# A change to a kernel

A Trainium2 kernel in raw Bass. Each change is traced through the code before it is run; then its result is given, and at the end why.

## The inputs

From the reference program:

~~~python
D_MODEL = 1024
BATCH = 1
SEQ = 128
DEPTH = 1
DEC_BATCH = 1
DEC_SEQ = 1024
PAST_LEN = 128
GRID_W = 64
RWKV_HEADS = 8
RWKV_HEAD_DIM = 64
RWKV_WIDTH = RWKV_HEADS * RWKV_HEAD_DIM
DECAY_LORA = 64
ICLR_LORA = 64
GATE_LORA = 128
N_DIRS = 2
FOURIER_GROUPS = 4
FOURIER_GROUP_DIM = 128
FOURIER_WIDTH = FOURIER_GROUPS * FOURIER_GROUP_DIM
N_BRANCHES = 2
D_FF = 2816
N_MOD = 9
NORM_EPS = 1e-6
GN_EPS = 64e-5
OFF_WD = 3 * RWKV_WIDTH
OFF_AD = OFF_WD + N_DIRS * DECAY_LORA
OFF_GD = OFF_AD + N_DIRS * ICLR_LORA
OFF_F = OFF_GD + GATE_LORA
OFF_GATE = OFF_F + FOURIER_WIDTH
PROJ_W = OFF_GATE + N_BRANCHES * D_MODEL
kernel_name = "hybrid_rwkv7_fnet_macaron_diffusion_step"
_drawn_inputs = setup_inputs
def setup_inputs(seed: int = 0) -> dict:
    key = jax.random.key(seed)
    ks = iter(jax.random.split(key, 40))
    nrm = lambda shape, s: jax.random.normal(next(ks), shape, jnp.float32) * s
    L, D = DEPTH, D_MODEL
    st_shape = (DEC_BATCH, DEPTH, RWKV_HEADS, RWKV_HEAD_DIM, RWKV_HEAD_DIM)
    conv = nrm((L, 3, 3 * RWKV_WIDTH), 0.2)
    conv = conv.at[:, 1].add(1.0)
    return {
        "x_prompt": nrm((BATCH, SEQ, D), 1.0),
        "x_sample": nrm((DEC_BATCH, DEC_SEQ, D), 1.0),
        "state_rwkv_fwd": nrm(st_shape, 0.5),
        "state_rwkv_bwd": nrm(st_shape, 0.5),
        "c": nrm((DEC_BATCH, D), 1.0),
        "c_ctx": nrm((D,), 1.0),
        "ada_w": nrm((L, D, N_MOD * D), 0.5 * D ** -0.5),
        "ada_b": nrm((L, N_MOD * D), 0.01),
        "norm_w": 1.0 + nrm((L, 3, D), 0.02),
        "ffn1_w13": nrm((L, D, 2 * D_FF), D ** -0.5),
        "ffn1_w2": nrm((L, D_FF, D), D_FF ** -0.5),
        "ffn2_w13": nrm((L, D, 2 * D_FF), D ** -0.5),
        "ffn2_w2": nrm((L, D_FF, D), D_FF ** -0.5),
        "w_in": nrm((L, D, PROJ_W), D ** -0.5),
        "gate_b": nrm((L, N_BRANCHES, D), 0.1),
        "conv_rkv": conv,
        "w0": nrm((L, N_DIRS, RWKV_WIDTH), 2.0) - 2.0,
        "w_up": nrm((L, N_DIRS, DECAY_LORA, RWKV_WIDTH), 0.5 * DECAY_LORA ** -0.5),
        "a0": nrm((L, N_DIRS, RWKV_WIDTH), 0.5),
        "a_up": nrm((L, N_DIRS, ICLR_LORA, RWKV_WIDTH), 0.5 * ICLR_LORA ** -0.5),
        "g_up": nrm((L, GATE_LORA, RWKV_WIDTH), GATE_LORA ** -0.5),
        "k_k": 0.85 + nrm((L, RWKV_WIDTH), 0.1),
        "k_a": 1.0 + nrm((L, RWKV_WIDTH), 0.1),
        "r_k": nrm((L, RWKV_HEADS, RWKV_HEAD_DIM), 0.1),
        "lnx_w": 1.0 + nrm((L, RWKV_WIDTH), 0.02),
        "lnx_b": nrm((L, RWKV_WIDTH), 0.02),
        "w_o_rwkv": nrm((L, RWKV_WIDTH, D), RWKV_WIDTH ** -0.5),
        "w_fourier": nrm((L, FOURIER_WIDTH, D), FOURIER_WIDTH ** -0.5),
        "w_out": nrm((L, D, D), D ** -0.5),
        "final_norm": 1.0 + nrm((D,), 0.02),
    }
def setup_inputs(seed=0):
    import zlib
    import numpy as np
    out = dict(_drawn_inputs(seed))
    spreads = {}
    factors = {'state_rwkv_fwd': 8.0,
     'state_rwkv_bwd': 8.0,
     'gate_b': 7.455,
     'lnx_w': 8.0,
     'lnx_b': 8.0,
     'final_norm': 2.932}
    for name, (base, spread) in spreads.items():
        noise = np.random.default_rng([zlib.crc32(name.encode()), seed]).standard_normal(out[name].shape)
        drawn = base * np.exp(spread * noise) if base else spread * noise
        out[name] = __import__('jax').numpy.asarray(drawn.astype(out[name].dtype))
    for name, factor in factors.items():
        out[name] = (out[name] * factor).astype(out[name].dtype)
    return out
~~~

## The kernel

This version passes the check below. Parts that the changes do not touch are left out, as marked.

~~~python
from contextlib import ExitStack, contextmanager
import numpy as np
import concourse.bass as bass
from concourse import mybir
ALU = mybir.AluOpType
ACT = mybir.ActivationFunctionType
F32 = mybir.dt.float32
F32R = mybir.dt.float32r
P = 128
D = 1024
KT = D // P
T_CTX = 128
T_LAT = 1024
T = T_CTX + T_LAT
CH = 384
NC = T // CH
F_TILES = 2816 // P
HEADS, HD = 8, 64
W = HEADS * HD
CT = W // P
CK = 64
FG, FD = 4, 128
LORA = 64
# ... lines 24 to 30 left out
GRID = 64
DFT_LEFT, DFT_EXTRA, DFT_W = 4096, 4608, 4616
PACK = {}
# ... lines 34 to 42 left out
class Kit:
# ... lines 44 to 54 left out
    def resident(self, name, shape, dt=F32):
        return self.ctx.enter_context(self.nc.sbuf_tensor(name, shape, dt))
# ... lines 57 to 98 left out
class Roots:
    SQ = 3
# ... lines 101 to 110 left out
    def given(self, eng, c, k):
        eng.wait_ge(self.prev.x_added, (self.prev.pairs - 1) * 24 + c * 8 + k + 1)
    def left(self, eng):
        eng.wait_ge(self.prev.up_done, self.prev.tiles * 3)
    def square(self, eng, owner, c, i):
# ... lines 116 to 121 left out
        out, src = self.sq[:, owner, n % self.SQ], self.at(self.kit.x, k, c)
        if owner == 0:
            ins = self.nc.scalar.activation(out, src, ACT.Square)
        else:
            ins = self.nc.gpsimd.tensor_tensor(out, src, src, ALU.mult)
        ins.then_inc(self.sq_ready[owner], 1)
    def stats(self, pe, c):
        pe.wait_ge(self.prev.g_ready, self.prev.pairs * 6)
# ... lines 130 to 145 left out
class Following(Roots):
# ... lines 147 to 176 left out
        engine = self.nc.vector if m % 2 else self.nc.gpsimd
# ... lines 178 to 231 left out
    def scalar(self, act, first_high):
        for i in range(4):
            self.square(act, 0, 0, i)
        act.wait_ge(self.prev.g_ready, self.prev.pairs * 6)
# ... lines 236 to 280 left out
class Opening:
# ... lines 282 to 288 left out
    def __init__(self, kit, ctx, scratch, tag):
        nc = kit.nc
        self.nc = nc
        with ExitStack() as before:
            self.first = before.enter_context(nc.sbuf_tensor("ada_first", [P, 2, 4, 2, D], F32))
            rows = before.enter_context(nc.sbuf_tensor("mod_rows", [P, 2, 2, D // 2], F32))
# ... lines 295 to 305 left out
        self.rows = [rows[:, 0], rows[:, 1], third]
# ... lines 307 to 316 left out
        self.S = {q: kit.sem(q) for q in names}
# ... lines 318 to 354 left out
    def turn(self, pe, i):
        pe.wait_ge(self.S["mod_rows_ready"], i * 2 + 2)
        for mt in range(KT):
            mm = self.nc.tensor.matmul(self.kit.banks[self.TURN_BANK[i]][:, 2 * mt:2 * mt + 2],
                                       self.rows[i][:, mt // 4, (mt % 4) * P:(mt % 4 + 1) * P], self.select[:],
# ... lines 360 to 390 left out
    def copy_rows(self, act, i, banks):
        for half in range(2):
            act.wait_ge(self.S["mod_rows_done"], 2 * i + half + 1)
            self.nc.scalar.activation(self.rows[i][:, half], self.kit.banks[banks[half]][:], ACT.Copy)\
                .then_inc(self.S["mod_rows_ready"], 1)
    def squares(self, owner, eng, c):
        mine = [m for m, (_, _, o) in enumerate(self.order) if o == owner]
        for i, m in enumerate(mine):
# ... lines 399 to 404 left out
            out, src = self.sq[:, owner, i % 2], self.at(self.kit.x, k, c)
            if owner == 0:
                ins = self.nc.scalar.activation(out, src, ACT.Square)
            elif owner == 1:
                ins = self.nc.vector.tensor_tensor(out, src, src, ALU.mult)
            else:
                ins = self.nc.gpsimd.tensor_tensor(out, src, src, ALU.mult)
            ins.then_inc(self.sq_ready[owner], 1)
    def scalar(self, act, split_weights):
        nc, kit, S = self.nc, self.kit, self.S
# ... lines 415 to 444 left out
        nc, kit, S = self.nc, self.kit, self.S
# ... lines 446 to 471 left out
    def add_section(self, dve, i):
        a = PACK["ada_b"][0]
        dve.wait_ge(self.S["mod_turned"], i + 1)
        self.nc.vector.tensor_tensor(self.kit.mod[:, i], self.kit.banks[self.TURN_BANK[i]][:, 0:2 * KT]
                                     .rearrange("p (m c) -> p m c", c=2),
                                     self.kit.vec[:, a + i * KT:a + (i + 1) * KT].rearrange("p (m c) -> p m c", c=1)
                                     .broadcast_to([P, KT, 2]), ALU.add).then_inc(self.S["section_added"], 1)
    def make_unit(self, dve, i, j):
        S = self.S
# ... lines 481 to 492 left out
    def add_units(self, dve, i):
        a = PACK["ada_b"][0]
        dve.wait_ge(self.S["unit_turned"], i * 3 - 3)
        group = slice(i + 2, i + 3) if isinstance(i, int) else bass.ds(i + 2, 1)
        out = self.kit.mod[:].rearrange("p s m c -> p (s m) c").rearrange("p (g x) c -> p g x c", x=6)[:, group]
        bias = self.kit.vec[:, a:a + 9 * KT].rearrange("p (g x c) -> p g x c", x=6, c=1)[:, group]
        self.nc.vector.tensor_tensor(out, self.kit.banks[7][:, self.AT:self.AT + 12]
                                     .rearrange("p (g x c) -> p g x c", g=1, c=2),
                                     bias.broadcast_to([P, 1, 6, 2]), ALU.add).then_inc(self.S["section_added"], 1)
# ... lines 502 to 525 left out
        nc, kit, S = self.nc, self.kit, self.S
# ... lines 527 to 556 left out
def hidden_stage(kit, tag, tiles, ku, w_up, w_down, norm, moving, combine, gate, prev=None):
# ... lines 558 to 570 left out
    pairs = tiles // 2
    part = Part()
    part.tiles, part.pairs, part.up_done, part.x_added, part.g_ready, part.w_ready = \
        tiles, pairs, up_done, x_added, g_ready, w_ready
    with ExitStack() as ctx:
# ... lines 576 to 607 left out
        def sync(sp):
# ... lines 609 to 624 left out
            if prev:
                sp.wait_ge(prev.x_added, prev.pairs * 24)
# ... lines 627 to 636 left out
        def scalar(act):
# ... lines 638 to 671 left out
            with act.Fori(1, pairs - 1) as i:
                pair(i)
            pair(pairs - 1, last=True)
# ... lines 675 to 683 left out
        def vector(dve):
# ... lines 685 to 736 left out
            else:
                with dve.Fori(1, pairs - 1) as i:
                    pair(i)
            pair(pairs - 1, last=True)
            part.follow.beside_vector(dve, lambda c, d: add_to_x(pairs - 1, c, d))
        def gpsimd(pool):
# ... lines 743 to 757 left out
            with pool.Fori(1, pairs) as i:
                pair(i)
        def tensor(pe):
            if norm_part:
                norm_part.tensor(pe)
            def up(i, par, c, early):
# ... lines 764 to 772 left out
                for j, q in enumerate("ab"):
                    hi, lo = moving[j]
                    for k in range(ku):
                        cols, toks = slice(k * P, (k + 1) * P), slice(c * CH, (c + 1) * CH)
                        for m, (w, v) in enumerate(((wlo, hi), (whi, lo), (whi, hi))):
                            mm = nc.tensor.matmul(kit.banks[2 * slot + j][:, 0:CH], w[q][:, par, cols],
# ... lines 779 to 781 left out
            def down(i, c, first=False, stats=None):
# ... lines 783 to 785 left out
                for d in range(KT):
                    if not (first and c == 0 and d < 4):
                        pe.wait_ge(x_added, i * 24 + (c * 8 + d - 3))
                    cols = slice(d * P, (d + 1) * P)
                    for par in range(2):
                        for m, (w, v) in enumerate(((wlo, g_hi), (whi, g_lo), (whi, g_hi))):
                            mm = nc.tensor.matmul(kit.banks[4 + d % 4][:, 0:CH], w["d"][:, par, cols], v[par][:, c],
# ... lines 793 to 815 left out
            else:
                with pe.Fori(1, pairs - 1) as i:
                    pair(i)
            pair(pairs - 1, last=True)
            down(pairs - 1, NC - 1, stats=1)
# ... lines 821 to 854 left out
def projection(kit, mix, x_saved, cst, kd_sum, streams, v_back, g_last, prev):
# ... lines 856 to 866 left out
    S = {q: kit.sem("wo_" + q) for q in names}
# ... lines 868 to 873 left out
    part = lambda c: slice(c * CH, (c + 1) * CH)
    made = lambda p, c: 2 * c + p + 1 if p < 2 else p * 3 + c + 1
    by_chunk = lambda v: v.rearrange("p (k t) -> p k t", t=CK)
# ... lines 877 to 881 left out
    with ExitStack() as ctx:
# ... lines 883 to 890 left out
        g_pad = buf("wo_g_pad", [P, 2, T // CK, CK + 1])
# ... lines 892 to 897 left out
        outs = lambda d: tuple(by_chunk(v) for v in (a_out[:], r_row, learn[:, d], keep[:, d]))\
            if d == 0 else (by_chunk(padded[:, 0, 0:T]), g_pad[:, 1, :, 1:CK + 1], by_chunk(learn[:, 1]), by_chunk(keep[:, 1]))
        bank = kit.banks
        def sync(sp):
# ... lines 902 to 904 left out
            sp.wait_ge(prev.x_added, prev.pairs * 24)
            for dst, src in ((cst.squares, "squares"), (lora_w, "lora_up")):
                sp.dma_start(dst[:], kit.dram[src]).then_inc(const_loaded, 16)
# ... lines 908 to 977 left out
        def scalar(act):
# ... lines 979 to 987 left out
            def learning(ct, d, c):
# ... lines 989 to 992 left out
                for m, (dst, name, ready) in enumerate(((rates[:, d], "w0", "lam_ready"), (learn[:, d], "a0", "a_ready"))):
                    act.wait_ge(S["lora_done"], 2 * n + m + 1)
                    src, bias = bank[6 + m], kit.col(name, d * CT + ct)
                    if d == 0:
                        ins = nc.scalar.activation(dst[:, part(c)], src[:, 0:CH], ACT.Sigmoid, bias=bias)
                    elif c == 0:
                        nc.scalar.activation(dst[:, T_CTX - 1::-1], src[:, 0:T_CTX], ACT.Sigmoid, bias=bias)
                        ins = nc.scalar.activation(dst[:, T - 1:T - 1 - (CH - T_CTX):-1], src[:, T_CTX:CH], ACT.Sigmoid,
                                                   bias=bias)
                    else:
                        top = T + T_CTX - 1 - c * CH
                        ins = nc.scalar.activation(dst[:, top:top - CH:-1], src[:, 0:CH], ACT.Sigmoid, bias=bias)
# ... lines 1005 to 1009 left out
            def powers(ct, d):
# ... lines 1011 to 1013 left out
                nc.scalar.activation(g_pad[:, d, :, 1:CK + 1], by_chunk(rates[:, d]), ACT.Exp, scale=-DECAY_SCALE)
                nc.scalar.activation(g_last[:, d, ct], by_chunk(rates[:, d])[:, :, CK - 1], ACT.Exp, scale=-DECAY_SCALE)\
# ... lines 1016 to 1026 left out
            for p in range(J_END):
# ... lines 1028 to 1033 left out
                for c in range(NC):
# ... lines 1035 to 1038 left out
                    src = bank[3 * par + c]
                    if q is not None:
                        for cond, a, b in segments(c):
                            at = c * CH + a + 1 + 2 * cond
                            ins = nc.scalar.activation(padded[:, par, at:at + b - a], src[:, a:b], ACT.Copy)
                    elif j in (J_WD, J_AD, J_GD):
                        func = {J_WD: ACT.Tanh, J_AD: ACT.Copy, J_GD: ACT.Sigmoid}[j]
                        ins = nc.scalar.activation(row[:, par, part(c)], src[:, 0:CH], func)
                    elif j < J_GATE:
                        a = T_CTX if c == 0 else 0
                        if c == 0:
                            nc.scalar.activation(row[:, par, 0:T_CTX], src[:, 0:T_CTX], ACT.Copy)
                        rows = slice((c * CH + a - T_CTX) // GRID, ((c + 1) * CH - T_CTX) // GRID)
                        ins = nc.scalar.activation(row[:, par, T_CTX:T].rearrange("p (h r c) -> p r h c", h=2, c=GRID // 2)
                                                   [:, rows], src[:, a:CH].rearrange("p (r h c) -> p r h c", h=2, c=GRID // 2),
                                                   ACT.Copy)
                    else:
                        ins = nc.scalar.activation(row[:, par, part(c)], src[:, 0:CH], ACT.Sigmoid,
# ... lines 1057 to 1094 left out
        def vector(dve):
# ... lines 1096 to 1138 left out
            def products(ct, d):
# ... lines 1140 to 1146 left out
                for at, to, v in met(d, kk[:, ct % 2]):
                    ins = nc.vector.tensor_tensor(a[:, at // CK:to // CK], by_chunk(v),
                                                  g_pad[:, d, at // CK:to // CK, 0:CK], ALU.mult)
# ... lines 1150 to 1152 left out
                for at, to, v in met(d, r_row):
                    ins = nc.vector.tensor_tensor(r[:, at // CK:to // CK], by_chunk(v),
                                                  g_pad[:, d, at // CK:to // CK, 1:CK + 1], ALU.mult)
# ... lines 1156 to 1161 left out
            def fold(p):
# ... lines 1163 to 1175 left out
                for half, src in ((left, apart), (right, together)):
                    nc.vector.tensor_copy(half.rearrange("p (k r) c -> p k r c", k=2)[:, :, 1:8, 0], src)\
# ... lines 1178 to 1238 left out
        def tensor(pe):
            norm.tensor(pe)
            def lora_up(ct, d, c):
# ... lines 1242 to 1247 left out
                for m, ready in enumerate(("lam_ready", "a_ready")):
                    pe.wait_ge(S[ready], n)
                    rows = slice(LORA * m, LORA * (m + 1))
                    nc.tensor.matmul(bank[6 + m][:, 0:CH], lora_w[rows, d, ct * P:(ct + 1) * P], lora[rows, d, part(c)],
                                     start=True, stop=True).then_inc(S["lora_done"], 1)
            def sums(kc, c):
                pe.wait_ge(S["kk_squared"], kc + 1)
                pe.wait_ge(S["lam_ready"], 6 * kc)
                pe.wait_ge(S["a_ready"], 6 * kc)
                if c == 2:
                    pe.wait_ge(S["kk_rooted"], kc * NC + 1)
                nc.tensor.matmul(bank[6 + c % 2][:, 0:CH], cst.pair_ones, sq[:, part(c)], start=True, stop=True)\
                    .then_inc(S["kk_summed"], 1)
            def product(p, c):
                par = p % 2
                if p == 0:
                    norm.wait_ready(pe, c)
                if c == 0:
                    pe.wait_ge(w_ready, p + 1)
                if p >= 2:
                    pe.wait_ge(evicted, p * 3 + c - 5)
                for k in range(KT):
                    cols, toks = slice(k * P, (k + 1) * P), part(c)
                    for m, (wt, v) in enumerate(((wlo, h_hi), (whi, h_lo), (whi, h_hi))):
                        mm = nc.tensor.matmul(bank[3 * par + c][:, 0:CH], wt[:, par, cols], v[:, k, toks],
                                              start=(k == 0 and m == 0), stop=(k == KT - 1 and m == 2))
                mm.then_inc(proj_done, 1)
            for c in range(NC):
                product(0, c)
                if c == 1:
                    pe.wait_ge(prev.x_added, prev.pairs * 24)
                product(1, c)
            for p in range(2, J_END):
                for c in range(NC):
                    ct, w = window(p)
                    if w == 0:
                        lora_up(ct, 1, c)
                    if w == 1:
                        lora_up(ct, 0, c)
                    if w == 2 and c < 2 and ct + 1 < CT:
                        sums(ct + 1, c)
                    if w == 3 and c == 1 and ct + 1 < CT:
                        sums(ct + 1, 2)
                    if p == W_AT - 1:
                        if c == 0:
                            pe.wait_ge(const_loaded, 32)
                            sums(0, 0)
                            sums(0, 1)
                        if c == 2:
                            sums(0, 2)
                    product(p, c)
    stage = Part()
# ... lines 1300 to 1307 stand in the diff
    AR, BKV, NKR = 6, 5, 5
    BL = 16
    names = ("masks_in", "preset", "states_in", "states_out", "am_done", "am_ready", "n_out", "n45_ready",
             "lane_step", "turned_block", "full6", "free6", "full7", "free7", "u_done", "u_act", "u_dve", "z_done",
             "z_ready", "zg_ready", "o_step", "o_done", "o_ready", "wa1_done", "wa1_out", "wy_done")
    S = {q: kit.sem("sc_" + q) for q in names}
    ar_loaded = [kit.sem(f"sc_ar_loaded{p}") for p in range(AR)]
    bkv_loaded = [kit.sem(f"sc_bkv_loaded{p}") for p in range(BKV)]
    x_out = [kit.sem(f"sc_x_out{p}") for p in range(2)]
    n_in = [kit.sem(f"sc_n_in{p}") for p in range(2)]
    x_in = [kit.sem(f"sc_x_in{p}") for p in range(2)]
    FILLS6, FILLS7 = ("q4", "x32", "q5", "x64"), ("a", "y32", "v", "k", "y", "b", "wa0")
    f6 = lambda n, q: n * len(FILLS6) + FILLS6.index(q) + 1
    f7 = lambda n, q: n * len(FILLS7) + FILLS7.index(q) + 1
    LANE = 17
    with ExitStack() as ctx:
        buf = lambda name, shape, dt=F32: ctx.enter_context(nc.sbuf_tensor("sc_" + name, shape, dt))
        masks = buf("masks", [P, MASK_W])
        ar = buf("ar", [P, AR, 2, CT, P])
        bkv = buf("bkv", [P, BKV, 3, CT, P])
        nkr = buf("nkr", [P, NKR, 2, CT, 2, 2, CK])
        n45 = buf("n45", [P, 2, 2, HEADS, CK])
        xy16 = buf("xy16", [P, 2, 2, HEADS, CK])
        q_plus, x_wide, y_wide = (buf(n, [P, HEADS, CK]) for n in ("q_plus", "x_wide", "y_wide"))
        a_tall = buf("a_tall", [P, CT, 2, HD])
        k_tall, b_tall, v_tall = (buf(n, [P, 2, CT, 2, HD]) for n in ("k_tall", "b_tall", "v_tall"))
        wa, u = buf("wa", [P, 2, CT, CK]), buf("u", [P, 2, CT, HD])
        lane_n, lane_x = buf("lane_n", [64, 2, BL * (BL + 1)]), buf("lane_x", [64, 2, 2, BL * (BL + 1)])
        prod, half_way = buf("prod", [64, 512]), buf("half_way", [64, 8, 8])
        z = buf("z", [P, 2, 2, CT, HD])
        zg = buf("zg", [P, 2, CT, HD])
        y = y_wide
        block = ctx.enter_context(nc.Block())
        bank = kit.banks
        live = lambda k: 0 <= k < NU
        half = lambda e: slice(64 * e, 64 * e + 64)
        z_of = lambda k: z[:, 0 if k < 2 else 1, k % 2]
        eights = lambda v: v.rearrange("p (h t) -> p h t", h=HEADS)
        slots = range(-4, NU + 1)
        def first_visit(k):
            s, d = divmod(k, 2)
            return d == 0 if s == 0 else s <= NTT // 2
        def place(k):
            s, d = divmod(k, 2)
            tau = (s if d == 0 or s == 0 else NTT - s) * P
            return o[:, :, tau:tau + P] if d == 0 else o[:, :, tau + P - 1:tau - 1 if tau else None:-1]
        diagonal = lambda v: v.rearrange("p (g r) -> p g r", g=2)[:, :, 0:8 * BL].rearrange(
            "p g (s t) -> p g s t", t=BL)[:, :, :, 0:8]
        matrix = lambda v: v[:, 0:BL * BL].rearrange("p (s t) -> p s t", t=BL)
        @block.sync
        def _(sp):
            sp.dma_start(masks[:], kit.dram["masks"]).then_inc(S["masks_in"], 16)
            def load_ar(k):
                at = slice(k // 2 * P, k // 2 * P + P)
# ... lines 1362 to 1364 left out
            def load_bkv(k):
                at = slice(k // 2 * P, k // 2 * P + P)
                for q, src in ((0, streams[k % 2, 2]), (1, streams[k % 2, 3]), (2, v_rows[k % 2])):
                    sp.dma_start(bkv[:, k % BKV, q], src[:, :, at].rearrange("c p t -> p c t"))\
# ... lines 1369 to 1373 left out
            for m in slots:
                k = m + 2
                if live(k):
                    sp.wait_ge(S["turned_block"], k + 1)
                    for c, w in ((0, 0), (0, 1), (1, None)):
                        lanes = lane_x[32 * c:32 * c + 32, k % 2]
                        if c == 0:
                            out, src = x_blocks[k, 1 - w, w], lanes[:, w, 0:BL * BL]
                        else:
                            out = x_blocks[k].rearrange("c w p f -> p (c w) f")[:, 0:4:3]
                            src = lanes[:, :, 0:BL * BL]
                        sp.dma_start(out, src).then_inc(x_out[k % 2], 16)
# ... lines 1386 to 1389 left out
                    load_ar(k)
                    if k >= BKV:
                        sp.wait_ge(S["full7"], f7(k - BKV, "b"))
                    load_bkv(k)
                k = m + 2
                if live(k):
                    sp.wait_ge(x_out[k % 2], 48 * (k // 2 + 1))
                    if k >= 2:
                        sp.wait_ge(S["full7"], f7(k - 2, "y32"))
                    for c in range(2):
                        for b in range(4):
                            at = 64 * c + BL * b
                            sp.dma_start(xy16[at:at + BL, k % 2, :, :, BL * b:BL * b + BL]
                                         .rearrange("s w h t -> s (w h) t"),
                                         x_blocks[k, c].rearrange("w (h b) (s t) -> b s (w h) t", b=4, t=BL)[b]
                                         ).then_inc(x_in[k % 2], 16)
                k = m + 4
                if live(k):
                    sp.wait_ge(S["am_ready"], 4 * k + 4)
                    for c in range(2):
                        for b in range(4):
                            at = 64 * c + BL * b
                            sp.dma_start(n_blocks[k, c, :, b].rearrange("h s t -> s h t"),
                                         nkr[at:at + BL, k % NKR, :, :, 0, 0, BL * b:BL * b + BL]
                                         .rearrange("s e c t -> s (e c) t")).then_inc(S["n_out"], 16)
                    sp.wait_ge(S["n_out"], 128 * (k + 1))
                    if k >= 2:
                        sp.wait_ge(S["lane_step"], LANE * (k - 1))
                    sp.dma_start(lane_n[:, k % 2, 0:BL * BL], n_blocks[k].rearrange("c h b s t -> (c h b) (s t)"))\
                        .then_inc(n_in[k % 2], 16)
                if m in (1, 2):
                    d = m - 1
                    sp.wait_ge(S["z_ready"], 2 * d + 2)
                    sp.dma_start(states_out[d], z[:, 0, d]).then_inc(S["states_out"], 16)
            sp.wait_ge(S["states_out"], 32)
        @block.gpsimd
        def _(pool):
            for p in range(2):
                nc.gpsimd.memset(z[:, 0, p], 0.0).then_inc(S["preset"], 1)
            nc.gpsimd.memset(lane_x[:], 0.0).then_inc(S["preset"], 1)
            nc.gpsimd.memset(xy16[:], 0.0).then_inc(S["preset"], 1)
            nc.gpsimd.memset(n45[:], 0.0).then_inc(S["preset"], 1)
            pool.wait_ge(S["preset"], 5)
            for p in range(2):
                nc.gpsimd.memset(lane_x[:, p, 0, 0:BL * (BL + 1):BL + 1], 1.0).then_inc(S["preset"], 1)
            pool.wait_ge(S["masks_in"], 16)
            pool.wait_ge(S["states_in"], 32)
            def grown(m, c):
                if m or c:
                    pool.wait_ge(S["z_ready"], 2 * m + (1 if c else -1))
# ... lines 1440 to 1448 stand in the diff
            copy = lambda out, src: nc.scalar.activation(out, src, ACT.Copy)
            act.wait_ge(S["preset"], 7)
            def turn_block(k):
                act.wait_ge(S["lane_step"], LANE * (k + 1))
                copy(matrix(lane_x[:, k % 2, 1]).rearrange("p t s -> p s t"), matrix(lane_x[:, k % 2, 0]))\
                    .then_inc(S["turned_block"], 1)
            def from6(n, q, out):
                act.wait_ge(S["full6"], f6(n, q))
                copy(out, bank[6][:]).then_inc(S["free6"], 1)
            def from7(n, q, out):
                act.wait_ge(S["full7"], f7(n, q))
                copy(out, bank[7][:]).then_inc(S["free7"], 1)
            def corrected(m, c):
# ... lines 1462 to 1477 stand in the diff
            tall = lambda v: v.rearrange("p c e i -> p (c e i)")
            for m in slots:
                n = m + 1
                if live(m - 1) and first_visit(m - 1):
                    outputs(m - 1)
                if live(m + 2):
                    turn_block(m + 2)
                if live(m):
# ... lines 1486 to 1493 stand in the diff
                if live(m):
                    corrected(m, 1)
# ... lines 1496 to 1503 stand in the diff
                    from7(n, "b", tall(b_tall[:, n % 2]))
                    for c in range(2):
                        act.wait_ge(*((S["full7"], f7(n, "wa0")), (S["wa1_done"], n + 1))[c])
                        copy(wa[:, c], bank[(7, 5)[c]][:, 0:CT * CK].rearrange("p (c t) -> p c t", c=CT))                            .then_inc(S[("free7", "wa1_out")[c]], 1)
        @block.vector
        def _(dve):
            tt = nc.vector.tensor_tensor
            dve.wait_ge(S["masks_in"], 16)
            dve.wait_ge(S["preset"], 7)
            def outputs(k):
                dve.wait_ge(S["o_done"], k + 1)
                tt(place(k), bank[3][:].rearrange("p (c t) -> p c t", c=CT), place(k), ALU.add).then_inc(S["o_ready"], 1)
            def plus_one(n, q):
                dve.wait_ge(S["full6"], f6(n, q))
                tt(q_plus[:], eights(bank[6][:]), masks[:, M_EYE].rearrange("p (h t) -> p h t", h=1)
                   .broadcast_to([P, HEADS, CK]), ALU.add).then_inc(S["free6"], 1)
            def corrected(m, c):
                dve.wait_ge(S["u_done"], 2 * m + c + 1)
                nc.vector.tensor_copy(u[half(c), 1], bank[1][half(c), 0:CT * HD].rearrange("p (c i) -> p c i", c=CT))\
                    .then_inc(S["u_dve"], 1)
            def masked(k, r, e):
                dve.wait_ge(S["am_done"], 2 * k + r + 1)
                tt(nkr[:, k % NKR, e, 2 * r:2 * r + 2].rearrange("p c q m t -> p (c q) (m t)"),
                   bank[4 + e][:].rearrange("p (x f) -> p x f", x=4),
                   masks[:, M_WITHIN].rearrange("p (x f) -> p x f", x=1).broadcast_to([P, 4, 2 * CK]),
                   ALU.mult).then_inc(S["am_ready"], 1)
            def state(m, c):
                dve.wait_ge(S["z_done"], 2 * m + c + 1)
                dve.wait_ge(S["zg_ready"], 2 * m + c + 1)
                at = 2 * (m // 2) + c
                for ct in range(CT):
                    ins = nc.vector.scalar_tensor_tensor(z_of(m)[:, ct], bank[2][:, ct * HD:(ct + 1) * HD],
                                                         g_last[:, m % 2, ct, at:at + 1], zg[:, c, ct],
                                                         ALU.mult, ALU.add)
                ins.then_inc(S["z_ready"], 1)
            def row(k, s):
                L, base = 7 - s, LANE * k
                N, X = diagonal(lane_n[:, k % 2]), diagonal(lane_x[:, k % 2, 0])
                if s == 6:
                    dve.wait_ge(n_in[k % 2], 16 * (k // 2 + 1))
                    if k >= 2:
                        dve.wait_ge(x_out[k % 2], 48 * (k // 2))
                    nc.vector.tensor_copy(X[:, :, 6, 7:8], N[:, :, 6, 7:8]).then_inc(S["lane_step"], 1)
                    return
                done = base + 2 * (6 - s) - 1
                p = prod[:, 0:2 * L * L].rearrange("p (g t j) -> p g t j", g=2, t=L)
                dve.wait_ge(S["lane_step"], done)
                tt(p, N[:, :, s:s + 1, s + 1:8].broadcast_to([64, 2, L, L]),
                   X[:, :, s + 1:8, s + 1:8].rearrange("p g j t -> p g t j"), ALU.mult).then_inc(S["lane_step"], 1)
# ... lines 1553 to 1555 left out
            def corner(k, step):
# ... lines 1557 to 1560 left out
                if step == 0:
                    ins = tt(p, N[:, 0:8, 8:16].rearrange("p i (t j) -> p i t j", t=1).broadcast_to([64, 8, 8, 8]),
                             X[:, 8:16, 8:16].rearrange("p (i j) t -> p i t j", i=1).broadcast_to([64, 8, 8, 8]),
                             ALU.mult)
                elif step == 2:
                    ins = tt(p, X[:, 0:8, 0:8].rearrange("p i (t j) -> p i t j", t=1).broadcast_to([64, 8, 8, 8]),
                             half_way[:].rearrange("p (i j) t -> p i t j", i=1).broadcast_to([64, 8, 8, 8]), ALU.mult)
# ... lines 1568 to 1571 left out
            for m in slots:
                n, l, k = m + 1, m + 3, m + 4
                if live(n):
                    plus_one(n, "q4")
# ... lines 1576 to 1597 left out
                if live(n):
                    plus_one(n, "q5")
# ... lines 1600 to 1611 left out
        def _(pe):
# ... lines 1613 to 1616 left out
            def within(k, r):
# ... lines 1618 to 1620 left out
                if k or r:
                    pe.wait_ge(S["am_ready"], 4 * k + 2 * r)
                if r == 0 and k >= 4:
                    pe.wait_ge(S["wa1_out"], k - 3)
                for c2 in range(2):
                    ct = 2 * r + c2
                    for q in range(2):
                        for c in range(2):
                            for e in range(2):
                                at = c2 * 256 + q * 128
                                ins = mm(bank[4 + e][half(c), at:at + 2 * CK].rearrange("p (m t) -> p m t", m=2),
# ... lines 1632 to 1634 left out
            def fill6(n, q):
                pe.wait_ge(S["free6"], f6(n, q) - 1)
# ... lines 1637 to 1641 left out
            def turn(n, q, src):
                fill7(n, q)
                for ct in range(CT):
                    ins = nc.tensor.transpose(bank[7][:, ct * P:(ct + 1) * P], src[:, ct], cst.ident)
# ... lines 1646 to 1656 left out
            def read_out(m, c, ct, e):
# ... lines 1658 to 1662 left out
                at = ct * P + CK * c
                ins = mm(bank[3][half(e), at:at + CK], z_of(m)[half(e), ct], ar[half(e), m % AR, 1, ct, half(c)],
# ... lines 1665 to 1680 left out
            def within_chunk(m, q, c, ct, e):
                if ct == 0 and e == 0:
                    pe.wait_ge(S["am_ready"], 4 * m + 4)
                    pe.wait_ge(S["o_step"], 5 * m + {(1, 1): 1, (1, 0): 2, (0, 0): 4, (0, 1): 5}[q, c])
                left = u[half(c), e, ct] if q == 0 else v_tall[half(c), m % 2, ct, e]
                at, last = ct * P + CK * c, (q, c) == (0, 1)
                ins = mm(bank[3][half(e), at:at + CK], left, nkr[half(c), m % NKR, e, ct, q, 1],
# ... lines 1688 to 1690 left out
            def inverses_of_32(n):
                fill6(n, "x32")
                fill7(n, "y32")
                for h in range(HEADS):
# ... lines 1695 to 1697 left out
                x_done.then_inc(S["full6"], 1)
                y_done.then_inc(S["full7"], 1)
            def inverses_of_64(n):
                fill6(n, "x64")
                fill7(n, "y")
                for ct, e, h in heads:
                    for c in range(2):
                        x_done = product(bank[6], q_plus, x_wide, h, 1 - c, c)
                        y_done = mm(bank[7][half(c), h * HD:(h + 1) * HD], nkr[half(c), n % NKR, e, ct, 1, 0],
                                    v_tall[half(c), n % 2, ct, e], start=True, stop=True)
                x_done.then_inc(S["full6"], 1)
                y_done.then_inc(S["full7"], 1)
            def next_to_16(j, h):
                for c in range(2):
                    ins = product(bank[6], n45[:, j % 2, 0], xy16[:, j % 2, 1], h, c, 1 - c)
                return ins
            def next_to_32(n, h):
                for c in range(2):
                    ins = product(bank[6], n45[:, n % 2, 1], y_wide, h, c, 1 - c)
                return ins
            for m in slots:
# ... lines 1719 to 1746 left out
                if live(n):
                    turn(n, "v", bkv[:, n % BKV, 2])
                    fill6(n, "q5")
                    pe.wait_ge(S["free7"], f7(n, "y32"))
                    pe.wait_ge(S["n45_ready"], 2 * n + 2)
# ... lines 1752 to 1756 left out
                if live(n):
                    q_done.then_inc(S["full6"], 1)
# ... lines 1759 to 1768 left out
                if live(n):
                    turn(n, "b", bkv[:, n % BKV, 0])
                    fill7(n, "wa0")
                    pe.wait_ge(S["free6"], f6(n, "x64"))
                    pe.wait_ge(S["am_ready"], 4 * min(k + 1, NU))
                    for ct, e, h in heads:
                        for c in range(2):
                            ins = mm(bank[(7, 5)[c]][half(e), ct * CK:(ct + 1) * CK], a_tall[half(c), ct, e],
                                     x_wide[half(c), h], start=True, stop=True)
                            if h == HEADS - 1:
# ... lines 1779 to 1782 left out
                if live(j):
                    pe.wait_ge(x_in[j % 2], 128 * (j // 2 + 1))
                    pe.wait_ge(S["n45_ready"], 2 * j + 1)
                    if j:
                        fill6(j, "q4")
# ... lines 1788 to 1796 left out
                if live(j):
                    q_done.then_inc(S["full6"], 1)
def head_norm(kit, cst, mix, o, kd_sum, o_hi, o_lo, waves):
# ... lines 1800 to 1805 left out
    with ExitStack() as ctx:
# ... lines 1807 to 1813 left out
        ct_of, part = (lambda m: m // NC), (lambda m: slice(m % NC * CH, m % NC * CH + CH))
        at = lambda a, m: a[:, ct_of(m), part(m)]
# ... lines 1816 to 1882 left out
        def _(act):
# ... lines 1884 to 1898 left out
            def channels(u):
# ... lines 1900 to 1902 left out
                src = waves_bank(u)
                if u < 2:
                    for q in range(2):
                        ins = nc.scalar.activation(waves.g_ctx[:, :, 2 * u + q], src[:, q * 2 * FD:(q + 1) * 2 * FD]
                                                   .rearrange("p (a t) -> p a t", a=2), ACT.Copy)
                elif u == 2:
                    ins = nc.scalar.activation(waves.g_left[0:2, :], src[0:2, :], ACT.Copy)
                else:
                    ins = nc.scalar.activation(waves.g[:, u - 3], src[:], ACT.Copy)
# ... lines 1912 to 1952 left out
class Waves:
# ... lines 1954 to 1958 left out
    def matrices(self, kit, ctx):
# ... lines 1960 to 1962 left out
        ctx.enter_context(kit.nc.sbuf_tensor("fo_dft_rest", [P, DFT_W - DFT_LEFT], F32))
        self.dft_ctx = ctx.enter_context(kit.nc.sbuf_tensor("fo_dft_ctx", [P, 2, T_CTX], F32))
def fourier(kit, waves, f_hi, f_lo, x_saved):
# ... lines 1966 to 1969 left out
    with ExitStack() as ctx:
# ... lines 1971 to 1980 left out
        cols = lambda i: slice(512 * i, 512 * i + 512)
# ... lines 1982 to 1988 left out
        def _(pe):
            for q in range(FG):
                extra, ch = bank[4 + q][:, 0:512:256], slice(q * FD, (q + 1) * FD)
# ... lines 1992 to 2001 left out
            for q in range(FG):
                ch = slice(q * FD, (q + 1) * FD)
                if q == 3:
                    pe.wait_ge(s["ctx_ready"], 1)
                for n, i in enumerate(ORDER):
# ... lines 2007 to 2009 left out
                    for m, (w, v) in enumerate(((g_lo, dft_hi), (g_hi, dft_lo), (g_hi, dft_hi))):
                        nc.tensor.matmul(out[:], w[:, i, ch], v[:, cols(i)], start=(n == 4 and m == 0), stop=(n == 3 and m == 2),
# ... lines 2012 to 2019 left out
        def _(act):
            copy = lambda out, src: nc.scalar.activation(out, src, ACT.Copy)
            for n, i in enumerate(ORDER):
                copy(dft_hi[:, cols(i)], dft[:, cols(i)]).then_inc(s["hi"], 1)
                copy(g_hi[:, i], g[:, i]).then_inc(s["hi"], 1)
                if n == 3:
                    copy(left_rows[0:2, :], dft[0:2, DFT_LEFT:DFT_EXTRA])
                    copy(left_hi[0:2, :], g_left[0:2, :]).then_inc(s["left_hi"], 1)
            act.wait_ge(s["ctx_done"], 1)
            copy(ctx_out[:], bank[3][:]).then_inc(s["ctx_ready"], 1)
            for q in range(FG):
# ... lines 2031 to 2033 left out
                copy(odd[:, q % 2], bank[4 + q][:]).then_inc(s["odd_ready"], 1)
                if q == 0:
# ... lines 2036 to 2038 left out
                    copy(f_hi[:, :, 0:T_CTX], by_group(ctx_out[:])).then_inc(s["ctx_hi"], 1)
                act.wait_ge(s["whole"], 5 * (q + 1))
                copy(f_hi[:, q, T_CTX:T], whole[:, q % 2]).then_inc(s["out_hi"], 1)
        @block.vector
        def _(dve):
            tt = nc.vector.tensor_tensor
            for n, i in enumerate(ORDER):
                dve.wait_ge(s["hi"], 2 * n + 2)
                tt(dft_lo[:, cols(i)], dft[:, cols(i)], dft_hi[:, cols(i)].bitcast(F32), ALU.subtract)\
# ... lines 2048 to 2052 left out
            for q in range(FG):
# ... lines 2054 to 2059 left out
                pairs = lambda v: v.rearrange("p (h r) c -> p h r c", h=2)
# ... lines 2061 to 2063 left out
                tt(out[:, 1:8, 0:33:32].rearrange("p r c -> p c r"), pairs(even)[:, :, 1:8, 0], pairs(sine)[:, :, 1:8, 0],
                   ALU.add)
                tt(out[:, 15:8:-1, 0:33:32].rearrange("p r c -> p c r"), pairs(even)[:, :, 1:8, 0],
                   pairs(sine)[:, :, 1:8, 0], ALU.subtract).then_inc(s["whole"], 1)
# ... lines 2068 to 2120 left out
        at = norm.at
# ... lines 2122 to 2150 left out
                for k in range(KT):
                    scale(dve, c * KT + k)
        def gpsimd(pool):
            for c in range(NC):
                for i in range(4):
                    norm.square(pool, 1, c, i)
        def tensor(pe):
            norm.stats(pe, 2)
    stage = Part()
    stage.engines(sync, scalar, vector, gpsimd, tensor)
    prev.follow = norm
    return stage
def program(nc, dram, y_out, states_out):
    scratch = lambda name, shape, dt=F32: nc.dram_tensor(name, shape, dt).ap()
    mix, x_saved = scratch("mix", (J_END, P, T)), scratch("x_saved", (KT, P, T))
    streams, v_back = scratch("streams", (2, 4, CT, P, T)), scratch("v_back", (CT, P, T))
    n_blocks = scratch("n_blocks", (2 * NTT, 2, HEADS, 4, 16, 16))
    x_blocks = scratch("x_blocks", (2 * NTT, 2, 2, 32, 256))
    with ExitStack() as ctx:
        kit = Kit(nc, ctx, dram)
        mixer = ExitStack()
        with ExitStack() as decays:
            with kit.stage():
                first = ffn(kit, "ffn1", 0, "ffn1_w13", "ffn1_w2")
                cst = Constants(kit, mixer)
                o, kd_sum = kit.x[:, 0:CT], kit.x[:, CT:KT]
                g_last = decays.enter_context(nc.sbuf_tensor("g_last", [P, 2, CT, T // CK], F32))
                run(nc, [first, projection(kit, mix, x_saved, cst, kd_sum, streams, v_back, g_last, first)])
            with kit.stage():
                scans(kit, cst, streams, (mix[2 * CT:3 * CT], v_back), n_blocks, x_blocks, o, g_last,
                      dram["states"], states_out)
        half_of = lambda branch: [mixer.enter_context(nc.sbuf_tensor(f"{branch}_{q}", [P, CT, T], F32R))
                                  for q in ("hi", "lo")]
        halves = [half_of("rwkv")]
        with ExitStack() as before:
            waves = Waves(kit, before)
        halves.append(half_of("fourier"))
        with ExitStack() as ctx_fourier:
            waves.matrices(kit, ctx_fourier)
            with kit.stage():
                head_norm(kit, cst, mix, o, kd_sum, *halves[0], waves)
            with kit.stage():
                fourier(kit, waves, *halves[1], x_saved)
        with kit.stage():
            merged = merge(kit, mix, halves)
            mixer.close()
            second = ffn(kit, "ffn2", 2, "ffn2_w13", "ffn2_w2", merged)
            run(nc, [merged, second, final_norm(kit, y_out, second)])
def mask_array():
    s, t = np.arange(P)[:, None] % CK, np.arange(CK)[None, :]
# ... lines 2201 to 2206 stand in the diff
def dft_arrays():
    def parts(angle, n, sign):
        return np.stack([np.cos(angle), sign * np.sin(angle)], 1).astype(np.float64) / np.sqrt(n)
    j = np.arange(FD)
    features = parts(2 * np.pi * (np.outer(j, j) % FD) / FD, FD, 1).reshape(FD, 2 * FD)
    t = np.arange(T_CTX)
    context = parts(2 * np.pi * (np.outer(t, t) % T_CTX) / T_CTX, T_CTX, -1)
    rows = T_LAT // GRID
    r, c = np.divmod(np.arange(T_LAT), GRID)
    edge = c % 32 == 0
    tok_r = np.where(edge & (r > 8), r - 8, r)
    tok_c = np.where(edge & (r % 8 != 0), np.where(r > 8, 32, 0), c)
    even, odd = np.flatnonzero(c >= 32), np.flatnonzero(c < 32)
    left = np.array([0, T_LAT // 2])
    def turns(a, b):
        return (np.outer(tok_r[a], tok_r[b]) % rows) / rows + (np.outer(tok_c[a], tok_c[b]) % GRID) / GRID
    cosine = lambda a, b: np.cos(2 * np.pi * turns(a, b)) / np.sqrt(T_LAT)
    sine = -np.sin(2 * np.pi * turns(odd, even)) / np.sqrt(T_LAT)
    sine[np.isin(odd, left)] = 0.0
    sine[:, r[even] % 8 + c[even] % 32 == 0] = 0.0
    tiles = lambda m: m.reshape(4, P, -1).transpose(1, 0, 2).reshape(P, -1)
    rest = np.zeros((P, 512))
    rest[:2] = cosine(left, even)
    latents = np.concatenate([tiles(cosine(even, even)), tiles(sine), rest, tiles(cosine(even, left))], 1)
    return [a.astype(np.float32) for a in (features, context, latents)]
def up_tiles(w, n):
    k = w.shape[0] // P
    return w.reshape(k, P, n, P).transpose(2, 1, 0, 3).reshape(n, P, k * P)
def kernel(x_prompt, x_sample, state_rwkv_fwd, state_rwkv_bwd, c, c_ctx, ada_w, ada_b, norm_w, ffn1_w13, ffn1_w2,
           ffn2_w13, ffn2_w2, w_in, gate_b, conv_rkv, w0, w_up, a0, a_up, g_up, k_k, k_a, r_k, lnx_w, lnx_b,
           w_o_rwkv, w_fourier, w_out, final_norm):
    import concourse.bacc as bacc
    from concourse.bass_utils import run_bass_kernel_spmd
    a = np.asarray
    vectors = dict(ada_b=ada_b, norm_w=norm_w, final_norm=final_norm, gate_b=gate_b, conv=conv_rkv, w0=w0, a0=a0,
                   k_k=k_k, k_a=k_a, r_k=r_k, lnx_w=lnx_w, lnx_b=lnx_b)
    rows = [a(vectors[n]).reshape(-1, P) for n in PACK if n != "c"] + [a(c_ctx).reshape(-1, P), a(c).reshape(-1, P)]
    features, context, latents = dft_arrays()
    pair_ones = np.kron(np.eye(2, dtype=np.float32), np.ones((HD, HD), np.float32))
    def w13(w):
        w = a(w)[0]
        return np.stack([up_tiles(w[:, :F_TILES * P], F_TILES), up_tiles(w[:, F_TILES * P:], F_TILES)])
    def states(s):
        return a(s).reshape(CT, 2, HD, HD).transpose(1, 3, 0, 2).reshape(P, CT, HD)
    arrays = {
        "vec": np.concatenate(rows, 0).T,
        "xT": np.concatenate([a(x_prompt)[0], a(x_sample)[0]], 0).T.reshape(KT, P, T),
        "ada_w": a(ada_w)[0].reshape(4, 2, P, 9, D).transpose(3, 0, 2, 1, 4),
        "select": np.equal(np.arange(P)[:, None] % 32, np.arange(2)).astype(np.float32),
        "ffn1_w13": w13(ffn1_w13), "ffn1_w2": a(ffn1_w2)[0].reshape(F_TILES, P, D),
# ... lines 2257 to 2262 left out
        "masks": mask_array(), "reset": reset_array(), "squares": np.stack([np.eye(P, dtype=np.float32), pair_ones], 1),
# ... lines 2264 to 2273 left out
    s = got["out_states"].reshape(2, 2, HD, CT, HD).transpose(0, 3, 1, 4, 2).reshape(2, 1, 1, HEADS, HD, HD)
    return (np.ascontiguousarray(y[None, :T_CTX]), np.ascontiguousarray(y[None, T_CTX:]),
            np.ascontiguousarray(s[0]), np.ascontiguousarray(s[1]))
~~~

## The check

Each version is built for the chip and then run in the instruction-level simulator with its race detector on. The run must end, and the outputs must be finite and agree with the reference within bounds. A version can fail by a data race, a semaphore race, a deadlock, NaN or inf, wrong values, a read of memory that it has not written, or a refusal by the build. The simulator fills memory that was never written with NaN and refuses most reads of bytes that still belong to an earlier tile.

## Change 1, to the kernel above

~~~diff
--- before.py
+++ after.py
@@ -1300,8 +1300,8 @@
     stage.engines(sync, scalar, vector, gpsimd, tensor)
     prev.follow = norm
     return stage
-M_WITHIN, M_EYE = slice(0, 128), slice(128, 192)
-MASK_W = 192
+M_WITHIN, M_EYE, M_16, M_32 = slice(0, 128), slice(128, 192), slice(192, 256), slice(256, 320)
+MASK_W = 320
 def scans(kit, cst, streams, v_rows, n_blocks, x_blocks, o, g_last, states_in, states_out):
     nc = kit.nc
     NU = 2 * NTT
@@ -1440,9 +1440,21 @@
                 nc.gpsimd.tensor_tensor(zg[:, c], z_of(m),
                                         g_last[:, m % 2, :, 2 * (m // 2) + c:2 * (m // 2) + c + 1]
                                         .broadcast_to([P, CT, HD]), ALU.mult).then_inc(S["zg_ready"], 1)
+            def level(k, w):
+                pool.wait_ge(S["am_ready"], 4 * k + 4)
+                if k >= 2:
+                    pool.wait_ge(S["full6"], f6(k - 2, ("q4", "q5")[w]))
+                pairs = lambda v: v.rearrange("p h (x g t) -> p h x g t", g=2, t=(BL, 2 * BL)[w])[:, :, :, 1]
+                src = nkr[:, k % NKR, :, :, 0, 0].rearrange("p e c t -> p (e c) t")
+                mask = masks[:, (M_16, M_32)[w]].rearrange("p (h t) -> p h t", h=1).broadcast_to([P, HEADS, CK])
+                nc.gpsimd.tensor_tensor(pairs(n45[:, k % 2, w]), pairs(src), pairs(mask), ALU.mult).then_inc(S["n45_ready"], 1)
             for m in slots:
                 if live(m):
                     grown(m, 0)
+                if live(m + 2):
+                    level(m + 2, 0)
+                    level(m + 2, 1)
+                if live(m):
                     grown(m, 1)
         @block.scalar
         def _(act):
@@ -1462,16 +1474,6 @@
                 act.wait_ge(S["u_done"], 2 * m + c + 1)
                 copy(u[half(c), 0], bank[0][half(c), 0:CT * HD].rearrange("p (c i) -> p c i", c=CT))\
                     .then_inc(S["u_act"], 1)
-            def level(k, w):
-                act.wait_ge(S["am_ready"], 4 * k + 4)
-                if k >= 2:
-                    act.wait_ge(S["full6"], f6(k - 2, ("q4", "q5")[w]))
-                side = (BL, 2 * BL)[w]
-                for at in range(0, P, 2 * side):
-                    rows, cols = slice(at, at + side), slice(at % CK + side, at % CK + 2 * side)
-                    ins = copy(n45[rows, k % 2, w, :, cols],
-                               nkr[rows, k % NKR, :, :, 0, 0, cols].rearrange("p e c t -> p (e c) t"))
-                ins.then_inc(S["n45_ready"], 1)
             def outputs(k):
                 act.wait_ge(S["o_done"], k + 1)
                 copy(place(k), bank[3][:].rearrange("p (c t) -> p c t", c=CT)).then_inc(S["o_ready"], 1)
@@ -1486,8 +1488,6 @@
                     corrected(m, 0)
                 if live(n):
                     from7(n, "a", tall(a_tall[:]))
-                if live(m + 2):
-                    level(m + 2, 0)
                 if live(n):
                     from6(n, "x32", x_wide[:].rearrange("p h t -> p (h t)"))
                     from7(n, "y32", y_wide[:].rearrange("p h t -> p (h t)"))
@@ -1496,8 +1496,6 @@
                 if live(n):
                     from7(n, "v", tall(v_tall[:, n % 2]))
                     from7(n, "k", tall(k_tall[:, n % 2]))
-                if live(m + 2):
-                    level(m + 2, 1)
                 if live(n):
                     from6(n, "x64", x_wide[:].rearrange("p h t -> p (h t)"))
                     from7(n, "y", y[:].rearrange("p h t -> p (h t)"))
@@ -2201,6 +2199,8 @@
     out = np.zeros((P, MASK_W), np.float32)
     out[:, M_WITHIN] = np.concatenate([s < t, s <= t], 1)
     out[:, M_EYE] = s == t
+    out[:, M_16] = (s // 32 == t // 32) & (s // 16 != t // 16)
+    out[:, M_32] = s // 32 != t // 32
     return out
 def reset_array():
     return np.broadcast_to((np.arange(T) % CK != 0).astype(np.float32), (P, T))
~~~

### Trace

1. Hunks in order.
   - Hunk 1: `M_16` = 192:256 and `M_32` = 256:320 are added and `MASK_W` goes from 192 to 320, so `masks` is [128, 320] fp32.
   - Hunk 2: a Pool `level(k, w)` reads `nkr` and `masks` and writes `n45`. It waits on `am_ready` and `full6` and increments `n45_ready`. Both calls sit between `grown(m, 0)` and `grown(m, 1)`.
   - Hunks 3 to 5: the ScalarE `level` and its two calls go.
   - Hunk 6: `mask_array` fills the two new column ranges.

2. Values for w=0. The old copies wrote rows 0:16 cols 16:32, rows 32:48 cols 48:64, rows 64:80 cols 16:32 and rows 96:112 cols 48:64. The new `pairs` splits 64 columns as x=2, g=2, t=16 and takes g=1: cols 16:32 and 48:64 on all 128 rows. With `s` = row % 64, `M_16` at t in 16:32 needs s//32 = 0 and s//16 != 1, which is s in 0:16. At t in 48:64 it needs s in 32:48. Rows 64 to 127 repeat this. The nonzero set is the old one.

3. Values for w=1. t=32 gives x=1 and cols 32:64. The old rows were 0:32 and 64:96. `M_32` there needs s//32 != 1, so s in 0:32 of each half. `M_32` is also 1 at s>=32, t<32, but g=0 is not selected, so those columns keep the zero of `memset(n45[:], 0.0)`.

4. Could the product with mask 0 meet NaN in rows the old copy never read? `masked(k, r, e)` writes `nkr[:, k % NKR, e, 2 * r:2 * r + 2]` over all rows, q, m and t. The four calls (r, e) cover the slot, and `am_ready >= 4k+4` waits for all four. Their PSUM source is written on both `half(c)`, all c2 and q. Every byte is written, and 0 times a finite value is 0.

5. Shapes and legality. `nkr[:, slot, :, :, 0, 0]` has e stride 4*256 = 1024 and c stride 256, so (e c) merges into one h of 8 at stride 256, the same head order as before. The result is [128, 8, 2, 16] or [128, 8, 1, 32]: three free dims, as the [64, 8, 8, 8] products of `corner` have. The mask has h step 0, and only its last dim is split after the broadcast. All three operands are SBUF fp32, so the GpSimd ban on PSUM is untouched, and all start at partition 0.

6. Space. The scan buffers sum as follows: 1280 masks + 24576 ar + 30720 bkv + 40960 nkr + 16384 n45 and xy16 + 6144 wide + 14336 tall + 4096 wa and u + 6528 lanes + 2304 prod and half_way + 6144 z and zg = 153472 bytes. With x (36864) and `g_last` (576) this is 190912 of about 212992. The remaining residents are partly unseen; the growth is 512 bytes.

7. First reads on Pool. `masks`: the queue already passes `pool.wait_ge(S["masks_in"], 16)` before `grown` is defined. The n45 memset raises `preset` to at most 5, and `pool.wait_ge(S["preset"], 5)` needs all five, so the zero fill is complete before any `level` write. The Trainium skill's GPSIMD page warns that consecutive Pool instructions do not hold back other cores. Here each element is written on its own partition, and the semaphore wait stands as well.

8. `n45_ready` counts. Slots run from -4; `live(m + 2)` first holds at m=-2, k=0, giving 1 then 2. At m=3, k=5 gives 11 and 12. At m=NU-3, k=NU-1 gives 2NU-1 and 2NU. PE waits `2 * j + 1` for q4 and `2 * n + 2` for q5, which match. Each Q7 core takes its share in order and completion needs all eight, so level(k, 1) cannot complete before level(k, 0). No other engine increments this semaphore now.

9. WAR on n45. Slot k%2 was last read for k-2: w=0 in `next_to_16`, w=1 in `next_to_32`. Those finish with `full6` at f6(k-2, "q4") and f6(k-2, "q5"), the values waited on. Matmuls complete in program order, so the increment covers earlier reads.

10. WAR on nkr. Does DVE overwrite a slot Pool still reads? `masked(k+5)` waits for `am_done` of within(k+5). PE reached that after q5(k), which waited `n45_ready >= 2k+2`, that is, both Pool reads of k. The order passes through PE and holds.

11. Waits removed from ScalarE: `am_ready` and `full6`. What leaned on them? x_wide and y_wide are rewritten after `full6` x32/x64 and `full7` y32/y, all behind their last PE readers. v_tall, k_tall and b_tall wait for `full7` of their own fill. `turn_block` waits for `lane_step`. None uses the dropped values, which concern q4(m), q5(m) and masked(m+2), all older.

12. The other direction: `n45_ready` used to tell PE about ScalarE progress. q5 reads y_wide and has its own `pe.wait_ge(S["free7"], f7(n, "y32"))`. The y fill reads v_tall, and `fill7(n, "y")` stands after v and k in `FILLS7`. x64 reads x_wide; `fill6(n, "x64")`, whose wait is f6-1, counts the ScalarE x32 release. wa0 reads a_tall behind `fill7(n, "wa0")`, and x_wide behind the explicit `free6` x64 wait. xy16 has `x_in`, and its memset precedes those DMAs through ScalarE's `preset` 7, `turned_block` and `x_out`. Each read has a wait of its own.

13. Deadlock. Slot m: level(m+2, *) needs masked(m+2), made in DVE slot m-2, and q4(m), q5(m), made in PE slots m-2 and m-1. q5(m) needs level(m, 1), Pool slot m-2. In front stands grown(m, 0), needing `z_ready >= 2m-1`, state(m-1, 0). grown(m, 1) needs state(m, 0), whose zg came from grown(m, 0). PE q5(m+1) in slot m needs level(m+1, 1), Pool slot m-1, already queued ahead of grown(m-1, 1). The q4(m+2) at the end of PE slot m needs level(m+2, 0), which stands before grown(m, 1). At m=-2 there is no grown and level(0) needs only masked(0). At m=NU-2 and later only grown remains. The exact place of `state` in DVE's slot is left out, but every Pool dependency points to the same slot's earlier work or to an older slot. No cycle appears.

14. Weighing. No fault was found. The riskiest new access is the full-row write of `n45` on Pool, closed by `pool.wait_ge(S["full6"], f6(k - 2, ("q4", "q5")[w]))` and by PE's `n45_ready` waits. What remains is lines not printed (PE's slot order, the declaration of the DRAM `masks`). The forecast is that the version passes.

Verdict before the run: it passes the check (chance of passing: 88 in 100).

### Result

The version passed the check. It also gave the right result on a Trainium2 chip.

## Why change 1 passed

A near version failed with a data race:

~~~text
RaceCondition: Serialization hazard (Pool instruction with Q7 core 0 reading SBUF partitions 32-47 then Pool instruction with Q7 core 2 reading SBUF partitions 32-47): the earlier instruction is Pool instruction #240 and engine Pool is only synchronized with Pool instructions through #232 when the current instruction issues; two Q7 cores both reading, or both writing, the same 16 SBUF partitions at the same time can corrupt data and hang the Pool engine (seen on trn2 hardware). Make the Pool engine wait for the earlier instruction's completion before it issues the current one.
Earlier instruction:
[cut]
~~~

From that version to this one:

~~~diff
--- before.py
+++ after.py
@@ -1301,6 +1301,6 @@
     prev.follow = norm
     return stage
-M_WITHIN, M_EYE = slice(0, 128), slice(128, 192)
-MASK_W = 192
+M_WITHIN, M_EYE, M_16, M_32 = slice(0, 128), slice(128, 192), slice(192, 256), slice(256, 320)
+MASK_W = 320
 def scans(kit, cst, streams, v_rows, n_blocks, x_blocks, o, g_last, states_in, states_out):
     nc = kit.nc
@@ -1445,10 +1445,8 @@
                 if k >= 2:
                     pool.wait_ge(S["full6"], f6(k - 2, ("q4", "q5")[w]))
-                side = (BL, 2 * BL)[w]
-                for at in range(0, P, 2 * side):
-                    rows, cols = slice(at, at + side), slice(at % CK + side, at % CK + 2 * side)
-                    ins = nc.gpsimd.tensor_copy(n45[rows, k % 2, w, :, cols],
-                                                nkr[rows, k % NKR, :, :, 0, 0, cols].rearrange("p e c t -> p (e c) t"))
-                ins.then_inc(S["n45_ready"], 1)
+                pairs = lambda v: v.rearrange("p h (x g t) -> p h x g t", g=2, t=(BL, 2 * BL)[w])[:, :, :, 1]
+                src = nkr[:, k % NKR, :, :, 0, 0].rearrange("p e c t -> p (e c) t")
+                mask = masks[:, (M_16, M_32)[w]].rearrange("p (h t) -> p h t", h=1).broadcast_to([P, HEADS, CK])
+                nc.gpsimd.tensor_tensor(pairs(n45[:, k % 2, w]), pairs(src), pairs(mask), ALU.mult).then_inc(S["n45_ready"], 1)
             for m in slots:
                 if live(m):
@@ -2202,4 +2200,6 @@
     out[:, M_WITHIN] = np.concatenate([s < t, s <= t], 1)
     out[:, M_EYE] = s == t
+    out[:, M_16] = (s // 32 == t // 32) & (s // 16 != t // 16)
+    out[:, M_32] = s // 32 != t // 32
     return out
 def reset_array():
~~~

The easiest place to break was how Pool's work is split among its Q7 cores. In a Pool compute instruction the cores count from the operand's start partition. Two cores both reading, or both writing, the same 16 partitions at once can corrupt data and hang the engine. The message states this hazard, and its core numbers fit that count.

The near version ran `nc.gpsimd.tensor_copy` on `nkr[rows, ...]` slices starting at 0, 32, 64 and 96 for w=0, and at 0 and 64 for w=1. In the copy that starts at 32, core 0 reads partitions 32-47. A Pool instruction over all 128 rows from partition 0 gives those partitions to core 2. That is the pair in the message: #240 is likely the w=0 copy at 32. The later one is likely `grown(0, 0)`, whose first call has no wait because `if m or c:` is false. Pool was synchronized only through #232.

This version has one `nc.gpsimd.tensor_tensor(pairs(n45[:, k % 2, w]), pairs(src), pairs(mask), ALU.mult)` on all rows, and `M_16` and `M_32` make the row choice. Every Pool compute instruction printed in `scans` starts at partition 0, so core k always has 16k to 16k+15. In the kernel before the change, ScalarE made the row copies, so no Q7 core touched them.

The trace in hindsight. The forecast was right. Steps 2 to 4 show that the mask product equals the old row copies, and step 5 notes that all operands start at partition 0. That fact closes the real risk, but the trace used it only for legality. Step 7 cites cores not holding one another back, but tests only that the `masks` load precedes Pool's reads and that the zero fill of `n45` precedes the writes of `level`. The overlap of two cores on one block of partitions was never asked about, so the closure is partial. The space sum recounts to 153472 and 190912 bytes. Step 13 rests partly on left-out lines: the place of `state` in DVE's slot and the value of `j` for q4. The pass settles the doubts over PE's slot order and the DRAM `masks` declaration.

To carry over. When row-sliced work moves to Pool, compare the start partitions of neighbouring Pool instructions: if they differ and no completion wait stands between them, two Q7 cores can meet on the same 16 partitions. Full-row operands with a mask keep the core map the same.
